# A change to a kernel

A Trainium2 kernel in Tile for eight cores. Each change is traced through the code before it is run; then its result is given, and at the end why.

## The inputs

From the reference program:

~~~python
D_MODEL = 2048
BATCH = 1
SEQ = 256
DEPTH = 2
N_A = DEPTH // 2
N_B = DEPTH - N_A
EXPAND = 2
D_INNER = EXPAND * D_MODEL
SSM_HEAD_DIM = 64
N_SSM_HEADS = D_INNER // SSM_HEAD_DIM
D_STATE = 128
N_GROUPS = 8
HEADS_PER_GROUP = N_SSM_HEADS // N_GROUPS
CONV_W = 4
CONV_DIM = D_INNER + 2 * N_GROUPS * D_STATE
IN_DIM = D_INNER + CONV_DIM + N_SSM_HEADS
CHUNK = 128
DIFF_HEAD_DIM = 64
N_DIFF_HEADS = D_MODEL // (2 * DIFF_HEAD_DIM)
Q_BLOCK = 128
NUM_BUCKETS = 32
MAX_DISTANCE = 128
D_FF = 4 * D_MODEL
NORM_EPS = 1e-6
kernel_name = "yoco_mamba2_diffattn_block"
~~~

The reference program's inputs, by name, type and shape, before any split over the cores:

~~~text
x: bfloat16 [1, 256, 2048]
a_in_proj: bfloat16 [1, 2048, 10304]
a_conv_w: bfloat16 [1, 4, 6144]
a_conv_b: bfloat16 [1, 6144]
a_dt_bias: bfloat16 [1, 64]
a_A_log: bfloat16 [1, 64]
a_D: bfloat16 [1, 64]
a_gate_norm_w: bfloat16 [1, 4096]
a_out_proj: bfloat16 [1, 4096, 2048]
kv_norm_w: bfloat16 [2048]
w_k: bfloat16 [2048, 2048]
w_v: bfloat16 [2048, 2048]
rel_bias: bfloat16 [32, 16]
b_w_q: bfloat16 [1, 2048, 2048]
b_lambda_q1: bfloat16 [1, 64]
b_lambda_k1: bfloat16 [1, 64]
b_lambda_q2: bfloat16 [1, 64]
b_lambda_k2: bfloat16 [1, 64]
b_subln_w: bfloat16 [1, 128]
b_out_proj: bfloat16 [1, 2048, 2048]
norm_pre_mix: bfloat16 [2, 2048]
norm_post_mix: bfloat16 [2, 2048]
norm_pre_mlp: bfloat16 [2, 2048]
norm_post_mlp: bfloat16 [2, 2048]
mlp_w1: bfloat16 [2, 2048, 8192]
mlp_w2: bfloat16 [2, 8192, 2048]
~~~

## The kernel

This version passes the check below. Parts that the changes do not touch are left out, as marked.

~~~python
import math
import ml_dtypes
import numpy as np
import concourse.bass as bass
import concourse.tile as tile
from concourse import mybir
BF = mybir.dt.bfloat16
F32 = mybir.dt.float32
ALU = mybir.AluOpType
ACT = mybir.ActivationFunctionType
AX = mybir.AxisListType
PSUM = bass.MemoryType.PSUM
DRAM = bass.MemoryType.DRAM
G = [list(range(8))]
EIGHT = ("core_a", "core_b", "hbm")
D = 2048
LAMBDA_INIT = 0.8 - 0.6 * math.exp(-0.3)
NEG = -1.0e30
def input_shard_spec():
    return {
        "a_dt_bias": (None, EIGHT),
        "a_A_log": (None, EIGHT),
# ... lines 23 to 33 left out
def _bucket(dist):
    n = np.maximum(dist, 0)
    nf = np.maximum(n, 1).astype(np.float32)
    large = 16 + (np.log(nf / np.float32(16)) / np.float32(math.log(8.0)) * np.float32(16)).astype(np.int32)
    return np.where(n < 16, n, np.minimum(large, 31))
def _constants():
    i = np.arange(128)
    eye = np.eye(128)
    perm = np.zeros((128, 128))
    upto = (i[:, None] <= i[None, :]).astype(np.float64)
    after = (i[:, None] > i[None, :]).astype(np.float64)
    hot = np.zeros((128, 512))
    m = np.arange(512)
# ... lines 47 to 52 left out
    spread[i // 16, i] = 1.0
    pack = np.concatenate([eye, perm, upto, after, spread, hot], axis=1).astype(ml_dtypes.bfloat16)
    same = (i[:, None] % 16 == i[None, :] % 16).astype(np.float32) / D
    return pack, np.concatenate([same, np.eye(128, dtype=np.float32), np.ones((128, 128), np.float32)], axis=1)
def kernel(tc, ins, outs):
    nc = tc.nc
    PE, V, S, P = nc.tensor, nc.vector, nc.scalar, nc.gpsimd
    out = outs[0]
    with (
        tc.tile_pool(name="w", bufs=26) as wp,
        tc.tile_pool(name="one", bufs=1) as one,
        tc.tile_pool(name="two", bufs=2) as two,
        tc.tile_pool(name="k1", bufs=12) as k1,
        tc.tile_pool(name="k2", bufs=8) as k2,
        tc.tile_pool(name="acc", bufs=3, space=PSUM) as acc,
        tc.tile_pool(name="zp", bufs=1, space=PSUM) as zp,
        tc.tile_pool(name="aux", bufs=4, space=PSUM) as aux,
        tc.tile_pool(name="dr", bufs=1, space=DRAM) as dr,
        tc.manual_schedule(engines={mybir.EngineType.PE, mybir.EngineType.DVE, mybir.EngineType.Activation, mybir.EngineType.Pool}),
    ):
        x_tok = [two.tile([128, D], BF, name="x_tok", tag="slots") for _ in range(2)]
        x = ins["x"][0]
        rows0 = one.tile([16, 128], BF, name="rows0")
        pk_np, fk_np = _constants()
        pk = one.tile([128, pk_np.shape[1]], BF, name="pk")
        same_t = one.tile([128, 128], F32, name="same_t")
        pk_d = nc.inline_tensor(pk_np, name="pk_c")
        ident, perm, upto, after, spread = (pk[:, 128 * n : 128 * n + 128] for n in range(5))
        hot = pk[0:33, 640:1152]
        same = same_t[:]
        rows = one.tile([128, 128], BF, name="rows")
        V.memset(rows[:], 0.0)
        def vec_rows(ap):
            return ap.rearrange("(j p) -> j p", p=128)
        def x_load(eng, c, h):
            eng.dma_start(out=x_tok[c][:, 1024 * h : 1024 * h + 1024], in_=x[128 * c : 128 * c + 128, 1024 * h : 1024 * h + 1024])
        x_load(nc.sync, 0, 0)
        half = one.tile([128, 8], F32, name="half")
        V.memset(half[:], -0.5)
        warm = one.tile([128, 8], F32, name="warm")
# ... lines 93 to 98 left out
        hp = one.tile([128, 3, 8], BF, name="hp")
# ... lines 100 to 105 left out
        P.dma_start(out=rows[96:100, :], in_=cw[:, bass.ds(gpid * 128 + 4096, 128)])
        P.dma_start(out=rows[100:104, :], in_=cw[:, bass.ds(gpid * 128 + 5120, 128)])
        win = ins["a_in_proj"][0].rearrange("(k p) n -> p k n", p=128)
        last_loads = []
        def load(dst, src, window):
            ins_ = nc.sync.dma_start(out=dst, in_=src)
            last_loads.append(ins_)
            if gate_on[0] is not None:
                tc.add_manual_dep(
                    ins_.ins,
                    gate_on[0].ins.name,
                    mybir.DependencyInfo(mybir.DependencyClass.Sync, mybir.DependencyReason.DATA),
                    reason="loads after the attention exchanges",
                )
            if len(last_loads) > window:
                tc.add_manual_dep(
# ... lines 122 to 129 left out
        def wt(shape, src):
            t = wp.tile([128] + shape, BF, tag="wt")
            n_tiles.append(t)
            w = 3
            if len(n_tiles) <= 15:
                load(t[:], src, 3)
            elif len(shape) == 1:
                h = shape[0] // 2
                load(t[:, 0:h], src[:, 0:h], w)
                load(t[:, h:], src[:, h:], w)
            else:
                h = shape[0] // 2
                load(t[:, 0:h, :], src[:, 0:h, :], w)
                load(t[:, h:, :], src[:, h:, :], w)
            return t
        P.dma_start(out=rows[104:108, :], in_=vec_rows(cb[bass.ds(gpid * 512, 512)]))
        P.dma_start(out=rows[108:109, :], in_=vec_rows(cb[bass.ds(gpid * 128 + 4096, 128)]))
        P.dma_start(out=rows[109:110, :], in_=vec_rows(cb[bass.ds(gpid * 128 + 5120, 128)]))
        wX = []
        for n in range(4):
            wX.append(wt([4, 512], win[:, 4 * n : 4 * n + 4, bass.ds(pid * 512 + 4096, 512)]))
            if n == 2:
                nc.sync.dma_start(out=pk[:, 128:512], in_=pk_d[:, 128:512])
                for i, k in enumerate(("a_dt_bias", "a_A_log", "a_D")):
                    nc.sync.dma_start(out=hp[:, i, :], in_=ins[k][0].partition_broadcast(128))
        wdt = one.tile([128, 16, 8], BF, name="wdt")
        load(wdt[:], win[:, :, bass.ds(pid * 8 + 10240, 8)], 3)
        wB = wt([16, 128], win[:, :, bass.ds(pid * 128 + 8192, 128)])
        wC = wt([16, 128], win[:, :, bass.ds(pid * 128 + 9216, 128)])
        wZ = [wt([4, 512], win[:, 4 * n : 4 * n + 4, bass.ds(pid * 512, 512)]) for n in range(4)]
        def late_params():
            q = P
            q.dma_start(out=rows[110:114, :], in_=vec_rows(ins["a_gate_norm_w"][0]))
            q.dma_start(out=rows[16:32, :], in_=vec_rows(ins["norm_pre_mlp"][0]))
            q.dma_start(out=rows[32:48, :], in_=vec_rows(ins["norm_pre_mlp"][1]))
            q.dma_start(out=rows[48:64, :], in_=vec_rows(ins["norm_pre_mix"][1]))
            q.dma_start(out=rows[64:80, :], in_=vec_rows(ins["kv_norm_w"]))
            q.dma_start(out=rows[114:115, :], in_=vec_rows(ins["b_subln_w"][0]))
            q.dma_start(out=pk[:, 512:640], in_=pk_d[:, 512:640])
            q.dma_start(out=pk[0:33, 640:1152], in_=pk_d[0:33, 640:1152])
            q.dma_start(out=same_t[:], in_=nc.inline_tensor(fk_np, name="fk_c")[:, 0:128])
            for n, (k, l) in enumerate((("norm_post_mix", 0), ("norm_post_mlp", 0), ("norm_post_mix", 1), ("norm_post_mlp", 1))):
                q.dma_start(out=post8[:, n, :], in_=ins[k][l].rearrange("(q f) -> q f", q=8))
            for c in range(2):
                q.dma_start(
                    out=x_own[:, c, :],
                    in_=x[bass.ds(gpid * 16 + 128 * c, 16), :].rearrange("i (q f) -> q i f", q=8),
                )
            q.dma_start(out=relb[0:32, :], in_=ins["rel_bias"][:, :])
            for n, k in enumerate(("b_lambda_q1", "b_lambda_k1", "b_lambda_q2", "b_lambda_k2")):
                q.dma_start(out=lam_in[:, n, :], in_=ins[k][0].partition_broadcast(128))
        post8 = one.tile([8, 4, 256], BF, name="post8")
        lam_in = one.tile([128, 4, 64], BF, name="lam_in")
        relb = one.tile([33, 2], BF, name="relb")
        V.memset(relb[:], 1.0)
        h_own = [one.tile([128, 256], F32, name=f"h_own{c}") for c in range(2)]
        x_own = one.tile([128, 2, 256], BF, name="x_own")
        def col_tiles(ap, rows_, cols, total):
            v = ap.rearrange("(k p) n -> p k n", p=128)
            nk = v.shape[1]
            return {
                (h, n): wt([rows_, cols], v[:, rows_ * h : rows_ * h + rows_, cols * n : cols * n + cols])
                for n in range(total // cols)
                for h in range(nk // rows_)
            }
        tO = col_tiles(ins["a_out_proj"][0], 4, 512, D)
        def wO(k, n):
            return tO[k // 4, n][:, k % 4, :]
        def w1_tiles(l, t, js, hs=(0, 1)):
            v = ins["mlp_w1"][l].rearrange("(k p) n -> p k n", p=128)
            for j in js:
                for h in hs:
                    t[h, j] = wt([8, 256], v[:, 8 * h : 8 * h + 8, 256 * j : 256 * j + 256])
            return lambda kb, n: t[kb // 8, n // 2][:, kb % 8, 128 * (n % 2) : 128 * (n % 2) + 128]
        def w2_tiles(l, t, ns):
            v = ins["mlp_w2"][l].rearrange("(k p) n -> p k n", p=128)
            for n in ns:
                for h in range(2):
                    t[h, n] = wt([4, 512], v[:, 4 * h : 4 * h + 4, 512 * n : 512 * n + 512])
            return lambda k, n: t[k // 4, n][:, k % 4, :]
        w1a, w2a = w1_tiles(0, {}, range(4)), w2_tiles(0, {}, range(4))
        def proj_weights(ap):
            v = ap.rearrange("(k p) n -> p k n", p=128)
            return [wt([8, 256], v[:, 8 * n : 8 * n + 8, :]) for n in range(2)]
        wv = proj_weights(ins["w_v"])
        wk = proj_weights(ins["w_k"])
        wq = proj_weights(ins["b_w_q"][0])
        tO2 = col_tiles(ins["b_out_proj"][0], 2, 1024, D)
        def wo2(k, n):
            return tO2[0, n // 2][:, k, 512 * (n % 2) : 512 * (n % 2) + 512]
        t1b, t2b = {}, {}
        w1_tiles(1, t1b, range(2))
        ones_f = one.tile([128, 128], F32, name="ones_f")
        V.memset(ones_f[:], 1.0)
        pcol = one.tile([128, 128], F32, name="pcol")
        raw = one.tile([128, 6, 259], BF, name="raw")
        V.memset(raw[:, :, 0:3], 0.0)
        def rsqrt(dst, src):
            P.tensor_tensor(dst, src, half[:, 0 : src.shape[1]], ALU.pow)
        def b8(ap, n):
            return ap.unsqueeze(2).broadcast_to([128, 8, n])
        pc_ps = aux.tile([128, 128], BF, tag="aux")
        PE.transpose(pc_ps[:, 0:16], rows0[:], ident[0:16, 0:16])
        V.tensor_copy(pcol[:, 0:16], pc_ps[:, 0:16])
        ident_f = one.tile([128, 128], F32, name="ident_f")
        xsq = two.tile([128, D], BF, name="xsq", tag="send")
        ss_x = one.tile([128, 2], F32, name="ss_x")
        hpf = one.tile([128, 3, 8], F32, name="hpf")
        negA = one.tile([128, 8], F32, name="negA")
        uTh = [two.tile([128, 8, 256], BF, name="uT", tag="every", bufs=4) for _ in range(2)]
        def uT(kb, tok=slice(0, 256)):
            return uTh[kb // 8][:, kb % 8, tok]
        for c in range(2):
            for g in range(4):
                ps = (aux if g % 2 else acc).tile([128, 4, 128], BF, tag="aux" if g % 2 else "acc")
                for j in range(4):
                    kb = 4 * g + j
                    PE.transpose(ps[:, j, :], x_tok[c][:, 128 * kb : 128 * kb + 128], ident)
                if g == 3 or (g == 1 and c == 1):
                    for j in range(4):
                        kb = 4 * g + j
                        S.mul(uT(kb, slice(128 * c, 128 * c + 128)), ps[:, j, :], pcol[:, kb : kb + 1])
                else:
                    V.tensor_tensor(
                        uTh[g // 2][:, 4 * (g % 2) : 4 * (g % 2) + 4, 128 * c : 128 * c + 128],
                        ps[:],
                        pcol[:, 4 * g : 4 * g + 4].unsqueeze(2).broadcast_to([128, 4, 128]),
                        ALU.mult,
                    )
        for c in range(2):
            S.activation(xsq[:], x_tok[c][:], ACT.Square, accum_out=ss_x[:, c : c + 1])
        V.tensor_copy(ident_f[:], ident)
        xps = [(zp if n == 3 else acc).tile([128, 512], F32, name="xps", tag="z" if n == 3 else "acc") for n in range(4)]
        def x_block(n):
            for c in range(2):
                for kb in range(4 * n, 4 * n + 4):
                    for ct in range(4):
                        PE.matmul(
                            xps[ct][:, 128 * c : 128 * c + 128],
                            lhsT=wX[n][:, kb % 4, 128 * ct : 128 * ct + 128],
                            rhs=uT(kb, slice(128 * c, 128 * c + 128)),
                            start=kb == 0 and c == 0,
                            stop=kb == 15 and c == 1,
                        )
        x_block(0)
        x_block(1)
        pc2 = aux.tile([128, 46], BF, tag="aux")
        PE.transpose(pc2[:], rows[64:110, :], ident[64:110, 64:110])
        V.tensor_scalar(ss_x[:], ss_x[:], 1.0 / D, 1e-6, ALU.mult, ALU.add)
        rs_x = one.tile([128, 2], F32, name="rs_x")
        rsqrt(rs_x[:], ss_x[:])
        V.tensor_copy(pcol[:, 80:110], pc2[:, 16:46])
        cdiag = one.tile([128, 24, 128], BF, name="cdiag")
        def make_cdiag(eng, lo, hi):
            eng.tensor_tensor(
                cdiag[:, lo:hi, :],
                ident.unsqueeze(1).broadcast_to([128, hi - lo, 128]),
                pcol[:, 80 + lo : 80 + hi].unsqueeze(2).broadcast_to([128, hi - lo, 128]),
                ALU.mult,
            )
        make_cdiag(V, 0, 8)
        make_cdiag(P, 8, 16)
        make_cdiag(P, 16, 24)
        dgs = []
        for c in range(2):
            dg = k1.tile([128, 128], F32, name="dg", tag="k1")
            V.tensor_scalar(dg[:], ident_f[:], rs_x[:, c : c + 1], None, ALU.mult)
            dgs.append(dg)
        V.tensor_copy(hpf[:], hp[:])
        S.activation(negA[:], hpf[:, 1, :], ACT.Exp)
        V.tensor_scalar(negA[:], negA[:], -1.0, None, ALU.mult)
        x_block(2)
        rs_ps = aux.tile([128, 256], F32, tag="aux")
        for c in range(2):
            PE.matmul(rs_ps[:, 128 * c : 128 * c + 128], lhsT=ones_f[:], rhs=dgs[c][:], start=True, stop=True)
        rs_bc = one.tile([128, 256], F32, name="rs_bc")
        V.tensor_copy(rs_bc[:], rs_ps[:])
        x_block(3)
        xbc = one.tile([128, 6, 256], BF, name="xbc")
        def tap_col(ct, t):
            return 4 * t + ct if ct < 4 else 4 * ct + t
        def conv_raw(ct, ps):
            V.tensor_tensor(raw[:, ct, 3:259], ps[:, 0:256], rs_bc[:], ALU.mult)
        def conv_pe(ct):
            cv = aux.tile([128, 256], F32, tag="aux")
            for t in range(4):
                PE.matmul(cv[:], lhsT=cdiag[:, tap_col(ct, t), :], rhs=raw[:, ct, t : t + 256], start=t == 0, stop=t == 3)
            S.activation(xbc[:, ct, :], cv[:], ACT.Silu, bias=pcol[:, 104 + ct : 105 + ct])
        for ct in range(4):
            conv_raw(ct, xps[ct])
        dt_ps = aux.tile([128, 2, 8], F32, tag="aux")
        for c in range(2):
            for kb in range(16):
                PE.matmul(dt_ps[:, c, :], lhsT=uT(kb, slice(128 * c, 128 * c + 128)), rhs=wdt[:, kb, :], start=kb == 0, stop=kb == 15)
        dtv = one.tile([128, 2, 8], F32, name="dtv")
        dta = one.tile([128, 2, 8], F32, name="dta")
        for c in range(2):
            V.scalar_tensor_tensor(dtv[:, c, :], dt_ps[:, c, :], rs_x[:, c : c + 1], hpf[:, 0, :], ALU.mult, ALU.add)
        V.scalar_tensor_tensor(dta[:], dtv[:], -1.0, dtv[:], ALU.mult, ALU.max)
        S.activation(dta[:], dta[:], ACT.Exp, scale=-1.0)
        S.activation(dta[:], dta[:], ACT.Ln, bias=1.0)
        V.scalar_tensor_tensor(dtv[:], dtv[:], 0.0, dta[:], ALU.max, ALU.add)
        av = one.tile([128, 2, 8], F32, name="av")
        ah = one.tile([128, 2, 8], BF, name="ah")
        al = one.tile([128, 2, 8], BF, name="al")
        for c in range(2):
            V.tensor_tensor(av[:, c, :], dtv[:, c, :], negA[:], ALU.mult)
        V.tensor_copy(ah[:], av[:])
        V.tensor_tensor(al[:], av[:], ah[:], ALU.subtract)
        R = [None] * 4
        def make_R(c, eng):
            for n, a in enumerate((ah, al)):
                r = k2.tile([128, 8, 128], BF, name="R", tag="k2")
                eng.tensor_tensor(r[:], upto.unsqueeze(1).broadcast_to([128, 8, 128]), b8(a[:, c, :], 128), ALU.mult)
                R[2 * c + n] = r
        def decay(c):
            sm = aux.tile([128, 2, 8], F32, tag="aux")
            for lh, n in ((upto, 0), (after, 1)):
                PE.matmul(sm[:, n, :], lhsT=lh, rhs=ah[:, c, :], start=True, stop=False)
                PE.matmul(sm[:, n, :], lhsT=lh, rhs=al[:, c, :], start=False, stop=True)
            ecum = two.tile([128, 2, 8], F32, name="ecum")
            E = k2.tile([128, 8, 128], BF, name="E", tag="k2")
            for hf in range(2):
                ps = aux.tile([128, 4, 128], F32, tag="aux")
                for n in range(2):
                    PE.matmul(ps[:], lhsT=after, rhs=R[2 * c + n][:, 4 * hf : 4 * hf + 4, :], start=n == 0, stop=n == 1)
                S.activation(E[:, 4 * hf : 4 * hf + 4, :], ps[:], ACT.Exp)
            S.activation(ecum[:], sm[:], ACT.Exp)
            return ecum, E
        def bc_proj(ct, w):
            ps = aux.tile([128, 256], F32, tag="aux")
            for kb in range(16):
                PE.matmul(ps[:], lhsT=w[:, kb, :], rhs=uT(kb), start=kb == 0, stop=kb == 15)
            conv_raw(ct, ps)
        dec = [None, None]
        MT = [None, None]
        cbms = [None, None]
        def cb_mask(c):
            tok = slice(128 * c, 128 * c + 128)
            cbp = aux.tile([128, 128], F32, tag="aux")
            PE.matmul(cbp[:], lhsT=xbc[:, 4, tok], rhs=xbc[:, 5, tok], start=True, stop=True)
            cbm = k1.tile([128, 128], BF, name="cbm", tag="k1")
            V.tensor_tensor(cbm[:], cbp[:], upto, ALU.mult)
            cbms[c] = cbm
        def mask_decay(c, eng):
            mt = k2.tile([128, 8, 128], BF, name="MT", tag="k2")
            eng.tensor_tensor(mt[:], dec[c][1][:], cbms[c][:].unsqueeze(1).broadcast_to([128, 8, 128]), ALU.mult)
            MT[c] = mt
        zps = [None, None]
        def z_block(c, kbs):
            for kb in kbs:
                if kb == 0:
                    zps[c] = (acc, zp)[c].tile([128, 512], F32, name="zps", tag=("acc", "z")[c])
                PE.matmul(
                    zps[c][:],
                    lhsT=uT(kb, slice(128 * c, 128 * c + 128)),
                    rhs=wZ[kb // 4][:, kb % 4, :],
                    start=kb == 0,
                    stop=kb == 15,
                )
        state = one.tile([128, 512], BF, name="state")
        ys = [None, None]
        xds = [None, None]
        def ssd_x(c):
            tok = slice(128 * c, 128 * c + 128)
            xt = aux.tile([128, 8, 64], BF, tag="aux")
            for ct in range(4):
                PE.transpose(xt[:, 2 * ct : 2 * ct + 2, :].rearrange("p a b -> p (a b)"), xbc[:, ct, tok], ident)
            xd = k1.tile([128, 8, 64], BF, name="xd", tag="k1")
            V.tensor_tensor(xd[:], xt[:], b8(dtv[:, c, :], 64), ALU.mult)
            xD = k1.tile([128, 8, 64], BF, name="xD", tag="k1")
            V.tensor_tensor(xD[:], xt[:], b8(hpf[:, 2, :], 64), ALU.mult)
            xds[c] = (xd, xD)
        def ssd_y(c):
            xd, xD = xds[c]
            y = acc.tile([128, 8, 64], F32, name="y", tag="acc")
            for r in range(8):
                PE.matmul(y[:, r, :], lhsT=MT[c][:, r, :], rhs=xd[:, r, :], start=r == 0, stop=r == 7)
            ys[c] = k2.tile([128, 8, 64], F32, name="yy", tag="k2")
            V.tensor_tensor(ys[c][:], y[:], xD[:], ALU.add)
        bts = k1.tile([128, 128], BF, name="bts", tag="k1")
        xw = k1.tile([128, 8, 64], BF, name="xw", tag="k1")
        def state_in():
            bt = aux.tile([128, 128], BF, tag="aux")
            PE.transpose(bt[:], xbc[:, 4, 0:128], ident)
            S.copy(bts[:], bt[:])
            P.tensor_tensor(xw[:], xds[0][0][:], b8(dec[0][0][:, 1, :], 64), ALU.mult)
        def state_mm():
            st = aux.tile([128, 512], F32, tag="aux")
            PE.matmul(st[:], lhsT=bts[:], rhs=xw[:], start=True, stop=True)
            S.copy(state[:], st[:])
        def y_inter():
            yi = aux.tile([128, 8, 64], F32, tag="aux")
            PE.matmul(yi[:], lhsT=xbc[:, 5, 128:256], rhs=state[:], start=True, stop=True)
            yy = k2.tile([128, 8, 64], F32, name="yy", tag="k2")
            V.tensor_tensor(yy[:], yi[:], b8(dec[1][0][:, 0, :], 64), ALU.mult)
            V.tensor_tensor(yy[:], yy[:], ys[1][:], ALU.add)
            ys[1] = yy
        ggs = [None, None]
        def gate(c):
            sz = k2.tile([128, 512], F32, name="sz", tag="k2")
            gg = k1.tile([128, 512], BF, name="gg", tag="k1")
            S.activation(sz[:], zps[c][:], ACT.Silu, scale=rs_x[:, c : c + 1])
            V.tensor_tensor(gg[:], sz[:], ys[c][:].rearrange("p a b -> p (a b)"), ALU.mult)
            ggs[c] = gg
        def param_cols():
            pc3 = aux.tile([128, 128], BF, tag="aux")
            PE.transpose(pc3[:], rows[:], ident)
            V.tensor_copy(pcol[:, 16:80], pc3[:, 16:80])
            V.tensor_copy(pcol[:, 110:114], pc3[:, 110:114])
            V.tensor_scalar(pcol[:, 114:115], pc3[:, 114:115], 1.0 - LAMBDA_INIT, None, ALU.mult)
        bc_proj(4, wB)
        make_R(0, V)
        late_params()
        conv_pe(0)
        conv_pe(1)
        bc_proj(5, wC)
        make_R(1, V)
        conv_pe(2)
        conv_pe(3)
        conv_pe(4)
        z_block(0, range(0, 2))
        conv_pe(5)
        z_block(0, range(2, 4))
        dec[0] = decay(0)
        cb_mask(0)
        z_block(0, range(4, 6))
        ssd_x(0)
        mask_decay(0, V)
        dec[1] = decay(1)
        z_block(0, range(6, 9))
        ssd_y(0)
        param_cols()
        state_in()
        cb_mask(1)
        z_block(0, range(9, 16))
        gate(0)
        ssd_x(1)
        mask_decay(1, P)
        state_mm()
        z_block(1, range(0, 4))
        wpost = one.tile([128, 4, 256], BF, name="wpost")
        class Exchange:
            def __init__(self, n, pieces=0, split=False):
                self.outs = [two.tile([128, 8, 256], BF, name="every", tag="every", bufs=4)[:] for _ in range(n)]
# ... lines 475 to 479 left out
                if pieces:
                    self.slots = two.tile([128, 8, 256], BF, name="slots", tag="slots")
                    w = 128 // pieces
                    self.outs += [self.slots[w * k : w * k + w, :, :] for k in range(pieces)]
                self.block = tc.collective(
                    replica_groups=G,
                    shared_outs=whole + ([self.slots[:]] if pieces else []),
                    sems=len(self.outs),
                )
                self.cc = self.block.__enter__()
                self.inc = []
            def broadcast(self, src, **how):
                i = len(self.inc)
                self.inc.append(self.cc.remote_dma_broadcast_einops(self.outs[i], src, remote_sem=self.cc.sems[i], **how))
            def gather(self, mine):
                self.broadcast(mine, repeat="R p f -> S p R f")
            def scatter(self, send):
                k, w = len(self.inc) - self.n, D // self.pieces
                self.broadcast(
                    send[:, w * k : w * k + w],
                    rearrange="R (S i) (q f) -> S (q i) R f",
                    sizes=dict(q=8 // self.pieces),
                )
            def wait(self, i):
                self.cc.wait_inc(self.cc.sems[i], self.inc[i], acquire=[self.outs[i]])
                if i == len(self.outs) - 1:
                    self.block.__exit__(None, None, None)
                return self.outs[i]
            def received(self):
                for k in range(self.pieces):
                    self.wait(self.n + k)
                return self.slots
        shared = [None]
        def transposed_psum(src):
            ps = aux.tile([128, 2, 128], BF, tag="aux")
            for b in range(2):
                PE.transpose(ps[:, b, :], src[:, 128 * b : 128 * b + 128], ident)
            return ps
        def weighted(ps, wcol):
            mine = k1.tile([128, 256], BF, name="mine", tag="k1")
            handed[0] = V.tensor_tensor(
                mine[:].rearrange("p (b q i) -> p b q i", b=2, q=8),
                ps[:].rearrange("p b (q i) -> p b q i", q=8),
                pcol[:, wcol : wcol + 16].rearrange("p (q b) -> p b q", b=2).unsqueeze(3).broadcast_to([128, 2, 8, 16]),
                ALU.mult,
            )
            return mine
        epsv = [one.tile([128, 1], F32, name=f"epsv{c}") for c in range(2)]
        hms = [one.tile([128, 1], F32, name=f"hms{c}") for c in range(2)]
        every = [None, None]
        def exchange(c, slots, n, pe_sum, then):
            yield
            ss = two.tile([128, 4], F32, name="ss")
            sq = k1.tile([128, 256], BF, name="sq", tag="k1")
            mw = k1.tile([128, 256], F32, name="mw", tag="k1")
            if pe_sum:
                ms_ = []
                for h in range(2):
                    m = aux.tile([128, 128], F32, name="msum", tag="aux")
                    for r in range(8):
                        handed[1] = PE.matmul(
                            m[:], lhsT=ident, rhs=slots[:, r, 128 * h : 128 * h + 128], start=r == 0, stop=r == 7
                        )
                    ms_.append(m)
# ... lines 544 to 546 left out
            else:
                m = k1.tile([128, 256], F32, name="m", tag="k1")
                V.tensor_reduce(m[:], slots[:].rearrange("p r f -> p f r"), AX.X, ALU.add)
                S.activation(sq[:], m[:], ACT.Square, accum_out=ss[:, 0:1])
                V.tensor_tensor(mw[:], m[:], wpost[:, n, :], ALU.mult)
            if then == "attn":
                yield
                square_mw(mw, ss)
                more_stats(c, mw, ss)
            elif then == "mlp1" and pe_sum:
                square_mw(mw, ss)
            yield
            ag = Exchange(2, 2 if c == 1 else 0) if then == "attn" else Exchange(1, 0, then == "final")
            ncol = 3 if then == "attn" else 1
            ps = aux.tile([128, 3], F32, tag="aux")
            PE.matmul(ps[:, 0:ncol], lhsT=same, rhs=ss[:, 0:ncol], start=True, stop=not pe_sum)
            if pe_sum:
                PE.matmul(ps[:, 0:1], lhsT=same, rhs=ss[:, 3:4], start=False, stop=True)
            ms = two.tile([128, 1], F32, name="ms")
            V.tensor_scalar(ms[:], ps[:, 0:1], epsv[c][:] if n in (1, 3) else 1e-6, None, ALU.add)
            r = two.tile([128, 1], F32, name="rr", bufs=4)
            rsqrt(r[:], ms[:])
            hb = k1.tile([128, 256], BF, name="hb", tag="k1")
            if then == "attn":
# ... lines 571 to 574 left out
                ms2 = two.tile([128, 1], F32, name="ms2")
                V.tensor_scalar(ms2[:], hms[c][:], 0.0, 1e-6, ALU.max, ALU.add)
                r2 = two.tile([128, 1], F32, name="r2")
                rsqrt(r2[:], ms2[:])
                yield
                V.scalar_tensor_tensor(h_own[c][:], mw[:], r[:], h_own[c][:], ALU.mult, ALU.add)
                yield
                V.tensor_scalar(hb[:], h_own[c][:], r2[:], None, ALU.mult)
# ... lines 583 to 590 left out
                if c == 1:
                    shared[0] = ag
                else:
                    ag.wait(1)
                yield
                return
            if then == "mlp1":
                yield
            V.scalar_tensor_tensor(hb[:], mw[:], r[:], h_own[c][:], ALU.mult, ALU.add)
            if then == "final":
                for k in range(2):
# ... lines 602 to 605 left out
                yield
                return
            yield
            ps = transposed_psum(hb)
            ag.gather(weighted(ps, 16 if then == "mlp0" else 32)[:])
            every[c] = ag.wait(0)
            if then == "mlp1":
# ... lines 613 to 615 left out
            more_stats(c, mw, ss)
            V.scalar_tensor_tensor(h_own[c][:], mw[:], r[:], h_own[c][:], ALU.mult, ALU.add)
            yield
            ps = aux.tile([128, 3], F32, tag="aux")
            PE.matmul(ps[:, 0:2], lhsT=same, rhs=ss[:, 1:3], start=True, stop=True)
            new_hms(c, pre_hms(c, ps, 0, ms), r)
            V.tensor_scalar(epsv[c][:], hms[c][:], 0.0, 1e-6, ALU.max, ALU.add)
            V.scalar_tensor_tensor(epsv[c][:], epsv[c][:], 1e-6, epsv[c][:], ALU.mult, ALU.mult)
            yield
        def square_mw(mw, ss):
            sq = k1.tile([128, 256], BF, name="sq", tag="k1")
            S.activation(sq[:], mw[:], ACT.Square, accum_out=ss[:, 2:3])
        def more_stats(c, mw, ss):
            hm = k1.tile([128, 256], BF, name="hm", tag="k1")
            V.tensor_tensor_reduce(hm[:], h_own[c][:], mw[:], 2.0, 0.0, ALU.mult, ALU.add, accum_out=ss[:, 1:2])
        def pre_hms(c, ps, col, ms):
            t = two.tile([128, 2], F32, name="hst")
            V.reciprocal(t[:, 1:2], ms[:])
            V.scalar_tensor_tensor(hms[c][:], ps[:, col + 1 : col + 2], t[:, 1:2], hms[c][:], ALU.mult, ALU.add)
            V.tensor_copy(t[:, 0:1], ps[:, col : col + 1])
            return t
        def new_hms(c, t, r):
            V.scalar_tensor_tensor(hms[c][:], t[:, 0:1], r[:], hms[c][:], ALU.mult, ALU.add)
        def ublk(ev, kb):
            b, q = kb % 2, kb // 2
            o = 16 * (8 * b + q)
            return ev[:, :, o : o + 16]
        sends = [None, None]
        def project_out(c, lhs, rhs, scale=None, pieces=1):
            send = two.tile([128, D], BF, name="send", tag="send")
            nk = len(lhs)
            blocks = ((0, 0, 512, S), (1, 0, 512, S if nk == 8 else V), (2, 0, 512, S), (3, 0, 256, S), (3, 256, 512, V))
            for n, lo, hi, eng in blocks:
                ps = acc.tile([128, 512], F32, tag="acc")
                for k in range(nk):
                    PE.matmul(ps[:, lo:hi], lhsT=lhs[k], rhs=rhs(k, n)[:, lo:hi], start=k == 0, stop=k == nk - 1)
                    if k % 2 == 1 and k != nk - 1 and (n < 3 or k % 4 == 3):
                        yield
                dst = send[:, 512 * n + lo : 512 * n + hi]
                if eng is V:
                    last = V.tensor_scalar(dst, ps[:, lo:hi], 1.0 if scale is None else scale, None, ALU.mult)
                else:
                    S.activation(dst, ps[:, lo:hi], ACT.Copy, scale=1.0 if scale is None else scale)
                if n == 1 and pieces == 2:
                    if shared[0] is None:
                        shared[0] = Exchange(0, 2)
                    shared[0].scatter(send)
                if hi == 512 and n == 3:
                    handed[2] = last
                    if shared[0] is None:
                        shared[0] = Exchange(0, 1)
                    shared[0].scatter(send)
# ... lines 668 to 673 left out
        def ssd_gT(c):
            gg = ggs[c]
            gT = k1.tile([128, 4, 128], BF, name="gT", tag="k1")
            for h in range(2):
                gt = acc.tile([128, 2, 128], BF, tag="acc")
                for k in range(2):
                    PE.transpose(gt[:, k, :], gg[:, 256 * h + 128 * k : 256 * h + 128 * k + 128], ident)
                V.tensor_tensor(
                    gT[:, 2 * h : 2 * h + 2, :],
                    gt[:],
                    pcol[:, 110 + 2 * h : 112 + 2 * h].unsqueeze(2).broadcast_to([128, 2, 128]),
                    ALU.mult,
                )
            junk = k1.tile([128, 512], BF, name="junk", tag="k1")
            ss = two.tile([128, 1], F32, name="gss")
            S.activation(junk[:], gg[:], ACT.Square, accum_out=ss[:])
            V.tensor_scalar(ss[:], ss[:], 1.0 / 512, 1e-5, ALU.mult, ALU.add)
            rg = two.tile([128, 1], F32, name="rg")
            rsqrt(rg[:], ss[:])
            gTs[c] = (gT, rg)
        def ssd_out(c):
            gT, rg = gTs[c]
            return project_out(c, [gT[:, k, :] for k in range(4)], wO, rg[:])
        hTs = [None, None]
        def mlp_up(c, w1):
            hT = k2.tile([128, 8, 128], BF, name="hT", tag="k2")
            hTs[c] = hT
            ev = every[c]
            for hf in range(2):
                ps = acc.tile([128, 4, 128], F32, tag="acc")
# ... lines 704 to 717 left out
                rl = k1.tile([128, 4, 128], BF, name="rl", tag="k1")
# ... lines 719 to 721 left out
        def mlp_down(c, w2, pieces=1):
            hT = hTs[c]
            return project_out(c, [hT[:, n, :] for n in range(8)], w2, None, pieces)
        bias_m = one.tile([128, 2, 256], BF, name="bias_m")
        nlam = one.tile([128, 1], F32, name="nlam")
        def post_weights(ns):
            for n in ns:
                ps = aux.tile([128, 256], F32, tag="aux")
                PE.matmul(ps[:], lhsT=spread[0:8, :], rhs=post8[:, n, :], start=True, stop=True)
                S.copy(wpost[:, n, :], ps[:])
        def own_rows():
            st = two.tile([128, 2], F32, name="xst")
            for c in range(2):
                P.tensor_copy(h_own[c][:], x_own[:, c, :])
                sq = k1.tile([128, 256], BF, name="sq", tag="k1")
                S.activation(sq[:], x_own[:, c, :], ACT.Square, accum_out=st[:, c : c + 1])
            return st
        def own_stats(st):
            ps = aux.tile([128, 2], F32, tag="aux")
            PE.matmul(ps[:], lhsT=same, rhs=st[:], start=True, stop=True)
            for c in range(2):
                S.copy(hms[c][:], ps[:, c : c + 1])
        tvs = []
        tbs = []
        def attention_setup():
            for hd in range(2):
                ps = aux.tile([128, 512], F32, tag="aux")
                PE.matmul(ps[:], lhsT=relb[:, hd : hd + 1].broadcast_to([33, 128]), rhs=hot, start=True, stop=True)
                tb = k1.tile([128, 512], BF, name="tb", tag="k1")
                S.copy(tb[:], ps[:])
                tbs.append(tb)
        def attention_setup1():
            for hd in range(2):
                tv = dr.tile([128, 512], BF, name=f"tv{hd}")
                P.dma_start(out=tv[:], in_=tbs[hd][:])
                tvs.append(tv)
        def attention_setup2():
            for hd in range(2):
                t0 = tvs[hd][:]
                P.dma_start(out=bias_m[:, hd, :], in_=bass.AP(t0.tensor, t0.offset + 127, [[511, 128], [1, 256]]))
            lf = one.tile([128, 4, 64], F32, name="lf")
            P.tensor_copy(lf[:], lam_in[:])
            lj = one.tile([128, 64], F32, name="lj")
            ls = one.tile([128, 2], F32, name="ls")
            for n in range(2):
                V.tensor_tensor_reduce(lj[:], lf[:, 2 * n, :], lf[:, 2 * n + 1, :], 1.0, 0.0, ALU.mult, ALU.add, accum_out=ls[:, n : n + 1])
            S.activation(ls[:], ls[:], ACT.Exp)
            V.scalar_tensor_tensor(nlam[:], ls[:, 1:2], -LAMBDA_INIT, ls[:, 0:1], ALU.add, ALU.subtract)
        kT = one.tile([128, 2, 256], BF, name="kT")
        vt = one.tile([128, 2, 256], BF, name="vt")
        qTs = [None, None]
        def attn_proj(c):
            kv, u = every[c]
            tok = slice(128 * c, 128 * c + 128)
            qT = k1.tile([128, 2, 128], BF, name="qT", tag="k1")
            vT = k1.tile([128, 2, 128], BF, name="vT", tag="k1")
            qTs[c] = qT
            for dst, ws, ev, sc in ((kT[:, :, tok], wk, kv, 1.0), (qT[:], wq, u, 0.125), (vT[:], wv, kv, 1.0)):
                ps = acc.tile([128, 2, 128], F32, tag="acc")
# ... lines 781 to 795 left out
            vp = aux.tile([128, 2, 128], BF, tag="aux")
# ... lines 797 to 800 left out
        def attn_core(c):
            qT = qTs[c]
            nk = 128 * (c + 1)
            E = k2.tile([128, 4, 256], BF, name="aE", tag="k2")
            mx = two.tile([128, 4], F32, name="mx")
            sm = two.tile([128, 4], F32, name="asm")
            rc = two.tile([128, 4], F32, name="arc")
            lgs = []
            for cc_ in range(2):
                lg = aux.tile([128, 2, 256], F32, name="lg", tag="aux")
# ... lines 811 to 818 left out
            def top(cc_):
                V.tensor_reduce(mx[:, 2 * cc_ : 2 * cc_ + 2], lgs[cc_][:, :, 0:nk], AX.X, ALU.max, negate=True)
            def exps(n):
                hd, cc_ = n // 2, n % 2
                m = 2 * cc_ + hd
                S.activation(E[:, n, 0:nk], lgs[cc_][:, hd, 0:nk], ACT.Exp, bias=mx[:, m : m + 1], accum_out=sm[:, n : n + 1])
# ... lines 825 to 838 left out
            def scales(hd):
                V.reciprocal(rc[:, 2 * hd : 2 * hd + 2], sm[:, 2 * hd : 2 * hd + 2])
                yield
                V.tensor_scalar(rc[:, 2 * hd + 1 : 2 * hd + 2], rc[:, 2 * hd + 1 : 2 * hd + 2], nlam[:], None, ALU.mult)
                a1 = k1.tile([128, 256], BF, name="a1", tag="k1")
                if c == 0 and hd == 0:
                    V.tensor_scalar(a1[:, 0:nk], E[:, 2 * hd, 0:nk], rc[:, 2 * hd : 2 * hd + 1], None, ALU.mult)
                else:
                    S.activation(a1[:, 0:nk], E[:, 2 * hd, 0:nk], ACT.Copy, scale=rc[:, 2 * hd : 2 * hd + 1])
                a1s.append(a1)
                yield
            def joined(hd):
                a1 = a1s[hd]
                V.scalar_tensor_tensor(a1[:, 0:nk], E[:, 2 * hd + 1, 0:nk], rc[:, 2 * hd + 1 : 2 * hd + 2], a1[:, 0:nk], ALU.mult, ALU.add)
# ... lines 853 to 862 left out
            o = acc.tile([128, 2, 128], F32, name="o", tag="acc")
            oj = k1.tile([128, 128], BF, name="oj", tag="k1")
            os_ = two.tile([128, 2], F32, name="os_")
            ro = two.tile([128, 2], F32, name="ro")
            on = k1.tile([128, 2, 128], BF, name="on", tag="k1")
            aTs = []
            for hd in range(2):
                tp = aux.tile([128, 2, 128], BF, tag="aux")
                for kc in range(c + 1):
                    PE.transpose(tp[:, kc, :], a1s[hd][:, 128 * kc : 128 * kc + 128], ident)
                aT = k1.tile([128, 2, 128], BF, name="aT", tag="k1")
# ... lines 874 to 883 left out
            oc = k1.tile([128, 2, 128], BF, name="oc", tag="k1")
# ... lines 885 to 889 left out
            tp = aux.tile([128, 2, 128], BF, tag="aux")
            for hd in range(2):
                PE.transpose(tp[:, hd, :], on[:, hd, :], ident)
            oT = k1.tile([128, 2, 128], BF, name="oT", tag="k1")
# ... lines 894 to 897 left out
        def attn_out(c):
            return project_out(c, [oTs[c][:, hd, :] for hd in range(2)], wo2, None, 2 if c == 0 else 1)
        def weave(main, side=None, plan=(), rest=True):
            plan = list(plan)
            u = 0
            for _ in main:
                u += 1
                while side is not None and plan and plan[0] <= u:
                    plan.pop(0)
                    next(side, None)
            if side is not None and rest:
                for _ in side:
                    pass
        def weave2(main, *sides):
            sides = [(g, list(p)) for g, p in sides]
            u = 0
            for _ in main:
                u += 1
                for g, p in sides:
                    while p and p[0] <= u:
                        p.pop(0)
                        next(g, None)
            for g, _ in sides:
                for _ in g:
                    pass
        def chain(*gens):
            for g in gens:
                yield from g()
        def keep_busy(n, cols=512):
            ps = aux.tile([128, cols], F32, name="busy", tag="aux")
            for _ in range(n):
                PE.matmul(ps[:], lhsT=ident, rhs=raw[:, 4:6, 0:256] if cols == 512 else ident, start=True, stop=True)
        def run(g):
            for _ in g:
                pass
# ... lines 933 to 950 left out
        def mlp0_setup():
            for n in range(16):
                if n == 0:
                    run(x1)
                if n == 4:
                    attention_setup1()
                if n == 15:
                    attention_setup2()
                yield
        def both(main, side):
            for _ in main:
                next(side, None)
                yield
        def steps(g, n):
            for _ in range(n):
                next(g, None)
        MLP_PLAN = (1, 7, 15, 18, 22)
        MLP_PLAN_A = (1, 7, 7, 13, 13, 13, 13, 14, 18, 18, 18)
# ... lines 969 to 1029 left out
        def late1():
            yield from c1
            yield from attn_out(1)
        def late2():
            yield from exchange(1, sends[1], 2, False, "mlp1")
# ... lines 1035 to 1048 left out
~~~

## The check

Each version is built for the chip and then run in the instruction-level simulator with its race detector on. The run must end, and the outputs must be finite and agree with the reference within bounds. A version can fail by a data race, a semaphore race, a deadlock, NaN or inf, wrong values, a read of memory that it has not written, or a refusal by the build. The simulator fills memory that was never written with NaN and refuses most reads of bytes that still belong to an earlier tile. Tile gives a tile its slot at its first write; tiles of one tag take their slots in the order in which the code first writes them, while other ready work may be reordered; a deadlock over slots is found when the kernel is built.

## Change 1, to the kernel above

~~~diff
--- before.py
+++ after.py
@@ -219,8 +219,8 @@
             return tO2[0, n // 2][:, k, 512 * (n % 2) : 512 * (n % 2) + 512]
         t1b, t2b = {}, {}
         w1_tiles(1, t1b, range(2))
-        ones_f = one.tile([128, 128], F32, name="ones_f")
-        V.memset(ones_f[:], 1.0)
+        ones = one.tile([128, 128], BF, name="ones")
+        V.memset(ones[:], 1.0)
         pcol = one.tile([128, 128], F32, name="pcol")
         raw = one.tile([128, 6, 259], BF, name="raw")
         V.memset(raw[:, :, 0:3], 0.0)
@@ -231,7 +231,6 @@
         pc_ps = aux.tile([128, 128], BF, tag="aux")
         PE.transpose(pc_ps[:, 0:16], rows0[:], ident[0:16, 0:16])
         V.tensor_copy(pcol[:, 0:16], pc_ps[:, 0:16])
-        ident_f = one.tile([128, 128], F32, name="ident_f")
         xsq = two.tile([128, D], BF, name="xsq", tag="send")
         ss_x = one.tile([128, 2], F32, name="ss_x")
         hpf = one.tile([128, 3, 8], F32, name="hpf")
@@ -258,7 +257,6 @@
                     )
         for c in range(2):
             S.activation(xsq[:], x_tok[c][:], ACT.Square, accum_out=ss_x[:, c : c + 1])
-        V.tensor_copy(ident_f[:], ident)
         xps = [(zp if n == 3 else acc).tile([128, 512], F32, name="xps", tag="z" if n == 3 else "acc") for n in range(4)]
         def x_block(n):
             for c in range(2):
@@ -279,44 +277,70 @@
         rs_x = one.tile([128, 2], F32, name="rs_x")
         rsqrt(rs_x[:], ss_x[:])
         V.tensor_copy(pcol[:, 80:110], pc2[:, 16:46])
-        cdiag = one.tile([128, 24, 128], BF, name="cdiag")
-        def make_cdiag(eng, lo, hi):
-            eng.tensor_tensor(
-                cdiag[:, lo:hi, :],
-                ident.unsqueeze(1).broadcast_to([128, hi - lo, 128]),
-                pcol[:, 80 + lo : 80 + hi].unsqueeze(2).broadcast_to([128, hi - lo, 128]),
+        cdiag = one.tile([128, 16, 128], BF, name="cdiag")
+        V.tensor_tensor(
+            cdiag[:, 0:8, :].rearrange("p (t c) i -> p t c i", c=2),
+            ident.unsqueeze(1).unsqueeze(1).broadcast_to([128, 4, 2, 128]),
+            pcol[:, 80:96].rearrange("p (t c) -> p t c", c=4)[:, :, 0:2].unsqueeze(3).broadcast_to([128, 4, 2, 128]),
+            ALU.mult,
+        )
+        P.tensor_tensor(
+            cdiag[:, 8:16, :],
+            ident.unsqueeze(1).broadcast_to([128, 8, 128]),
+            pcol[:, 96:104].unsqueeze(2).broadcast_to([128, 8, 128]),
+            ALU.mult,
+        )
+        rs_hl = one.tile([128, 2, 2], BF, name="rs_hl")
+        V.tensor_copy(rs_hl[:, 0, :], rs_x[:])
+        V.tensor_tensor(rs_hl[:, 1, :], rs_x[:], rs_hl[:, 0, :], ALU.subtract)
+        dgs = []
+        for n in range(2):
+            dg = k1.tile([128, 2, 128], BF, name="dg", tag="k1")
+            V.tensor_tensor(
+                dg[:],
+                ident.unsqueeze(1).broadcast_to([128, 2, 128]),
+                rs_hl[:, n, :].unsqueeze(2).broadcast_to([128, 2, 128]),
                 ALU.mult,
             )
-        make_cdiag(V, 0, 8)
-        make_cdiag(P, 8, 16)
-        make_cdiag(P, 16, 24)
-        dgs = []
-        for c in range(2):
-            dg = k1.tile([128, 128], F32, name="dg", tag="k1")
-            V.tensor_scalar(dg[:], ident_f[:], rs_x[:, c : c + 1], None, ALU.mult)
             dgs.append(dg)
         V.tensor_copy(hpf[:], hp[:])
         S.activation(negA[:], hpf[:, 1, :], ACT.Exp)
         V.tensor_scalar(negA[:], negA[:], -1.0, None, ALU.mult)
         x_block(2)
         rs_ps = aux.tile([128, 256], F32, tag="aux")
-        for c in range(2):
-            PE.matmul(rs_ps[:, 128 * c : 128 * c + 128], lhsT=ones_f[:], rhs=dgs[c][:], start=True, stop=True)
+        for n in range(2):
+            PE.matmul(rs_ps[:], lhsT=ones[:], rhs=dgs[n][:], start=n == 0, stop=n == 1)
         rs_bc = one.tile([128, 256], F32, name="rs_bc")
         V.tensor_copy(rs_bc[:], rs_ps[:])
         x_block(3)
         xbc = one.tile([128, 6, 256], BF, name="xbc")
         def tap_col(ct, t):
-            return 4 * t + ct if ct < 4 else 4 * ct + t
+            return 2 * t + ct if ct < 2 else 8 + 4 * (ct - 4) + t
         def conv_raw(ct, ps):
             V.tensor_tensor(raw[:, ct, 3:259], ps[:, 0:256], rs_bc[:], ALU.mult)
         def conv_pe(ct):
             cv = aux.tile([128, 256], F32, tag="aux")
             for t in range(4):
                 PE.matmul(cv[:], lhsT=cdiag[:, tap_col(ct, t), :], rhs=raw[:, ct, t : t + 256], start=t == 0, stop=t == 3)
+            conv_silu(ct, cv)
+        def conv_silu(ct, cv):
             S.activation(xbc[:, ct, :], cv[:], ACT.Silu, bias=pcol[:, 104 + ct : 105 + ct])
-        for ct in range(4):
+        def conv_taps(eng, ct):
+            cv = k1.tile([128, 256], F32, name="cv", tag="k1")
+            for t in range(4):
+                w = pcol[:, 80 + 4 * t + ct : 81 + 4 * t + ct]
+                if t == 0:
+                    eng.tensor_scalar(cv[:], raw[:, ct, 0:256], w, None, ALU.mult)
+                else:
+                    eng.scalar_tensor_tensor(cv[:], raw[:, ct, t : t + 256], w, cv[:], ALU.mult, ALU.add)
+            return cv
+        for ct in (3, 2, 0, 1):
             conv_raw(ct, xps[ct])
+        def bc_proj(ct, w):
+            ps = aux.tile([128, 256], F32, tag="aux")
+            for kb in range(16):
+                PE.matmul(ps[:], lhsT=w[:, kb, :], rhs=uT(kb), start=kb == 0, stop=kb == 15)
+            conv_raw(ct, ps)
         dt_ps = aux.tile([128, 2, 8], F32, tag="aux")
         for c in range(2):
             for kb in range(16):
@@ -328,6 +352,9 @@
         V.scalar_tensor_tensor(dta[:], dtv[:], -1.0, dtv[:], ALU.mult, ALU.max)
         S.activation(dta[:], dta[:], ACT.Exp, scale=-1.0)
         S.activation(dta[:], dta[:], ACT.Ln, bias=1.0)
+        cv3 = conv_taps(P, 3)
+        cv2 = conv_taps(V, 2)
+        bc_proj(4, wB)
         V.scalar_tensor_tensor(dtv[:], dtv[:], 0.0, dta[:], ALU.max, ALU.add)
         av = one.tile([128, 2, 8], F32, name="av")
         ah = one.tile([128, 2, 8], BF, name="ah")
@@ -336,12 +363,10 @@
             V.tensor_tensor(av[:, c, :], dtv[:, c, :], negA[:], ALU.mult)
         V.tensor_copy(ah[:], av[:])
         V.tensor_tensor(al[:], av[:], ah[:], ALU.subtract)
-        R = [None] * 4
+        R = [None] * 2
         def make_R(c, eng):
-            for n, a in enumerate((ah, al)):
-                r = k2.tile([128, 8, 128], BF, name="R", tag="k2")
-                eng.tensor_tensor(r[:], upto.unsqueeze(1).broadcast_to([128, 8, 128]), b8(a[:, c, :], 128), ALU.mult)
-                R[2 * c + n] = r
+            R[c] = k2.tile([128, 8, 128], BF, name="R", tag="k2")
+            eng.tensor_tensor(R[c][:], upto.unsqueeze(1).broadcast_to([128, 8, 128]), b8(ah[:, c, :], 128), ALU.mult)
         def decay(c):
             sm = aux.tile([128, 2, 8], F32, tag="aux")
             for lh, n in ((upto, 0), (after, 1)):
@@ -351,16 +376,10 @@
             E = k2.tile([128, 8, 128], BF, name="E", tag="k2")
             for hf in range(2):
                 ps = aux.tile([128, 4, 128], F32, tag="aux")
-                for n in range(2):
-                    PE.matmul(ps[:], lhsT=after, rhs=R[2 * c + n][:, 4 * hf : 4 * hf + 4, :], start=n == 0, stop=n == 1)
+                PE.matmul(ps[:], lhsT=after, rhs=R[c][:, 4 * hf : 4 * hf + 4, :], start=True, stop=True)
                 S.activation(E[:, 4 * hf : 4 * hf + 4, :], ps[:], ACT.Exp)
             S.activation(ecum[:], sm[:], ACT.Exp)
             return ecum, E
-        def bc_proj(ct, w):
-            ps = aux.tile([128, 256], F32, tag="aux")
-            for kb in range(16):
-                PE.matmul(ps[:], lhsT=w[:, kb, :], rhs=uT(kb), start=kb == 0, stop=kb == 15)
-            conv_raw(ct, ps)
         dec = [None, None]
         MT = [None, None]
         cbms = [None, None]
@@ -438,19 +457,17 @@
             V.tensor_copy(pcol[:, 16:80], pc3[:, 16:80])
             V.tensor_copy(pcol[:, 110:114], pc3[:, 110:114])
             V.tensor_scalar(pcol[:, 114:115], pc3[:, 114:115], 1.0 - LAMBDA_INIT, None, ALU.mult)
-        bc_proj(4, wB)
+        bc_proj(5, wC)
         make_R(0, V)
         late_params()
+        conv_pe(4)
+        conv_silu(2, cv2)
         conv_pe(0)
         conv_pe(1)
-        bc_proj(5, wC)
+        conv_silu(3, cv3)
         make_R(1, V)
-        conv_pe(2)
-        conv_pe(3)
-        conv_pe(4)
-        z_block(0, range(0, 2))
         conv_pe(5)
-        z_block(0, range(2, 4))
+        z_block(0, range(0, 4))
         dec[0] = decay(0)
         cb_mask(0)
         z_block(0, range(4, 6))
~~~

### Trace

1. Hunks in order.
 - `ones_f` (F32) becomes `ones` (BF). `ident_f` and its copy go.
 - `cdiag` shrinks from 24 to 16 blocks. V builds 0:8 through a 4-D view; P builds 8:16.
 - `rs_hl` [128,2,2] BF is new. `dg` becomes two k1 tiles [128,2,128] BF. `rs_ps` becomes one two-matmul group over 256 columns.
 - `tap_col` is renumbered. `conv_silu` is split out of `conv_pe`. `conv_taps` adds F32 k1 tiles `cv`, one on P and one on V. `conv_raw` runs in the order 3, 2, 0, 1.
 - `bc_proj` moves up, and `bc_proj(4, wB)` is called before the end of the dt chain.
 - `R` keeps only the `ah` half, so k2 loses two tiles and `decay` loses a matmul per half.
 - The call sequence at the end is reordered.

2. Removed names. Every printed read of `ones_f`, `ident_f` and `make_cdiag` is inside changed lines. The left-out lines are described as untouched parts, and nothing printed reads the old names afterwards. `fk_np` is still loaded only in columns 0:128 into `same_t`, which does not change.

3. Does the split sum still give the row scale? `rs_hl[:, 0, :]` is the bf16 high part and `rs_hl[:, 1, :]` is `rs_x` minus it, rounded. For n=0, dg[k,c,i] = ident[k,i]·hi[k,c]. With `ones` as lhsT, column 128c+i of `rs_ps` sums over k to hi[i,c]. n=1 adds lo[i,c]. The remaining error is near 2^-17 relative, far below the bf16 rounding of `raw`. The values agree.

4. Accumulation bits for `rs_ps`. `start=n == 0` covers all 256 fp32 columns (1 KiB of one bank) and sets their bits; n=1 has start False and adds on the same columns. The Trainium skill's PSUM page describes this as the ordinary first_mm chain. The out is 2-D [128,256] against a 3-D rhs [128,2,128]; the printed `keep_busy` already pairs a 2-D `ps[:]` with `raw[:, 4:6, 0:256]`, so that operand form exists. lhsT and rhs are both BF.

5. Diagonal indices. The V build: `pcol[:, 80:96]` as (t c) with c=4, cut to 0:2, gives column 80+4t+c at cdiag index 2t+c.
 - ct=0, t=0: index 0, column 80.
 - ct=1, t=2: `tap_col` gives 5, and index 5 is t=2, c=1, column 89; the old formula 4t+ct gives 80+9=89.
 - ct=1, t=3: index 7, column 93.
 - ct=4, t=0: index 8, column 96. ct=5, t=3: 8+4+3=15, column 103; the old 4·5+3=23 gives 103.
 The last P block is 15, inside 16. `rows[96:100]` and `rows[100:104]` hold the B and C taps, copied to pcol 96:104 by `pcol[:, 80:110] <- pc2[:, 16:46]`, which precedes both builds.
 The three free dims of the V operand match the number in `weighted`, also a `V.tensor_tensor` with a broadcast last dim.

6. Direct taps. For t, `w` is column 80+4t+ct: ct=3 reads 83, 87, 91, 95; ct=2 reads 82, 86, 90, 94. These are the columns the old diagonals took for the same ct and t. The input is `raw[:, ct, t : t + 256]`; t=3 ends at 259, the tile's end. Columns 0:3 come from the memset, 3:259 from `conv_raw(ct, ...)`, called earlier for both. cv is fully written at t=0 before t=1 reads it. The bias is still 104+ct in `conv_silu`. Numerically, F32 accumulation replaces PSUM accumulation.

7. Is the P chain ordered? Each step reads and writes the same `cv`, so Tile's tracked dependencies order the steps. `raw` arrives from V through Tile's tracked dependency. All P operands are SBUF: `raw`, `pcol`, `cv`. The rule that GpSimd cannot touch PSUM is kept, since `xps[3]` is read by V, not P.

8. Are `eng.tensor_scalar` and `eng.scalar_tensor_tensor` legal on P with a [128,1] pointer scalar? The printed passing code uses P for `tensor_tensor`, `tensor_copy` and DMAs; `scalar_tensor_tensor` appears only on V. The Trainium skill states neither support nor a ban for this pair on GpSimd; its elementwise remarks concern speed. This question stays open as the leading build risk. On V, both SBUF inputs, `raw` and `cv`, start at partition 0, so the different-quadrant case does not arise.

9. k1 slots, 12, by first write: dg, dg, cv3, cv2, cbm0, xd0, xD0, bts, xw, cbm1, gg0, xd1; the thirteenth, xD1, takes the first dg's slot, free once the `rs_ps` group has run long before. The next takers reuse the second dg, then cv2 and cv3, whose last readers are `conv_silu(2, cv2)` and `conv_silu(3, cv3)` on S, traced before `decay(0)`. No k1 cycle appears. A cv is 256·4 = 1024 bytes, the same as `mw`, so the slot size does not grow.

10. k2 slots, 8: R0, R1, E0, MT0, E1, yy0, sz0, MT1, then later tiles. The old list had four R tiles first, so pressure falls. `R[c]` is written by `make_R(0)` and `make_R(1)` before `decay(0)` and `decay(1)` read it.

11. aux, 4 slots, and in-order engines. The sequence is rs_ps, dt_ps, B ps, C ps, cv(4), cv(0), cv(1), cv(5), z excluded. dt_ps is freed by V's two `scalar_tensor_tensor` reads. B ps is freed by V's `conv_raw(4)`, behind V's cv2 chain, which needs only `raw` and pcol. C ps needs V's `conv_raw(5)`, after `dtv` and `av`; those need `dta` from S's Exp and Ln, which precede every Silu on S. S then takes Silu 4, 2, 0, 1, 3, 5. Silu 3 waits for P, whose queue ahead of the taps holds the cdiag build and earlier small work. `late_params` comes after the taps on P, so no P item ahead of them depends on S's later Silu. No cycle closes.

12. PSUM accumulators: xps 0..2 in acc and 3 in zp. The new read order 3, 2, 0, 1 only changes which is released first; `z_block(0, ...)` takes its acc slot at kb=0, after all four V reads are traced, and V's reads wait only on x_block(3) and `rs_bc`.

13. Does any reader of `xbc` now run ahead of a writer? `cb_mask(0)` needs ct 4 and 5: `conv_pe(4)` and `conv_pe(5)` precede it. `ssd_x(0)` needs ct 0..3: Silu 2, 0, 1, 3 all precede it. `late_params` rewrites `rows[64:80]`, which pc2's transpose read earlier in trace order; its place relative to pc2 is unchanged.

14. Dropping `al` from R. E is exp of a segment sum of `ah` only. Each term errs by at most about 2^-9 relative and every term has one sign, so a sum of -1 is off by at most about 0.002, and for large sums the exponential is already small. Since x·exp(-x) peaks at 0.37, the absolute error in E is below about 0.001, and E is stored in bf16 anyway. `ecum` keeps both halves, so the slight mismatch between state decay and E stays at that size. Values should hold within bf16-scale bounds.

15. Weighing. Indices, values, slots and order all close on printed lines. The riskiest new access is P's in-place `cv` chain over `raw[:, 3, ...]`; its data is closed by `for ct in (3, 2, 0, 1): conv_raw(...)` before it and by `conv_silu(3, cv3)` after it. What is left is a build refusal of `scalar_tensor_tensor` on GpSimd, which no printed line or skill statement settles; loss of precision ranks below that. The forecast is a pass, with H as the main alternative.

Verdict before the run: it passes the check (chance of passing: 66 in 100).

### Result

The version was refused by the build.

~~~text
ValueError: I-553: Engine Pool is invalid for TensorScalarPtr instruction. Must be DVE. A scalar_tensor_tensor runs only on the Vector engine (DVE), and the compiler refuses the program. Use nc.vector.scalar_tensor_tensor
~~~

## Trying a fix

Step 8 left this open as the leading build risk. `cv3 = conv_taps(P, 3)` sends `eng.scalar_tensor_tensor` to Pool, and I-553 refuses that DVE-only form. Pool can keep ct 3 through `tensor_tensor`, which it already runs with broadcast operands; no other printed P call uses the refused form.

~~~diff
--- before.py
+++ after.py
@@ -328,7 +328,13 @@
         def conv_taps(eng, ct):
             cv = k1.tile([128, 256], F32, name="cv", tag="k1")
+            tap = k1.tile([128, 256], F32, name="tap", tag="k1") if eng is P else None
             for t in range(4):
                 w = pcol[:, 80 + 4 * t + ct : 81 + 4 * t + ct]
-                if t == 0:
+                if eng is P:
+                    part = cv if t == 0 else tap
+                    eng.tensor_tensor(part[:], raw[:, ct, t : t + 256], w.broadcast_to([128, 256]), ALU.mult)
+                    if t > 0:
+                        eng.tensor_tensor(cv[:], cv[:], tap[:], ALU.add)
+                elif t == 0:
                     eng.tensor_scalar(cv[:], raw[:, ct, 0:256], w, None, ALU.mult)
                 else:
~~~

Pool now issues four products and three adds, all `tensor_tensor` on SBUF from partition 0, so no refused form remains. The F32 `tap` takes 1024 bytes, no larger than `cv`, and one more of 12 k1 slots; both dg tiles are spent before xd1 and xD1 need slots. A fault hidden behind the refusal, in precision or in left-out lines, is the remaining risk. Chance of passing: 84 in 100.

The patched version passed the check.

The run confirms that the build accepts the Pool taps as `tensor_tensor` instructions and that the values hold; the patched version was not run on a chip. The patch cures the fault for the check, adds no order beyond the data flow, and keeps ct 3 on Pool. It costs three more Pool instructions and one k1 tile. Pool's t=0 `tensor_scalar` is replaced too, so the two runs do not show whether Pool would have accepted it.

## Why change 1 failed

The deciding rule comes from the message: a `scalar_tensor_tensor` runs only on the Vector engine. With `eng` as P, the steps t=1, 2 and 3 each issued one, while the twin call `conv_taps(V, 2)` issues them where they are allowed. Before the change, ct 3 went through `conv_pe(3)`, whose taps are matmuls on TensorE, so no such instruction existed for Pool.

On a chip. The build refuses this version, so no program exists and nothing reaches a chip.

The trace in hindsight. Step 8 raised the right question and named the right instruction, but left it open, and step 15 forecast a pass over it. The printed kernel gave a hint but no proof: the printed compute instructions that it issues on `P` are `tensor_tensor` or `tensor_copy`, and every printed `scalar_tensor_tensor` is on `V`. An instruction that no printed line issues on that engine deserved the higher weight. The refusing rule itself had to be known from the tools.

Step 9 counts correctly for the refused version: `state_in` follows `ssd_x(0)`, and `gate(0)` precedes `ssd_x(1)`, so xD1 is the thirteenth tile. In the patched version `tap` makes xd1 the thirteenth and xD1 the fourteenth, and they take the slots of the two dg tiles.

Step 14 states its bound too small. A bf16 value has eight significant bits, so rounding errs by up to about 2^-8 relative, not 2^-9; a sum of -1 can be off by about 0.004, and E by about 0.0014. The refusal does not depend on this, and the patched version passed with that loss of precision in it.

To carry over. When a change passes an engine as a parameter, check each instruction in the helper against what that engine accepts; a `scalar_tensor_tensor` handed to `nc.gpsimd` is refused by the build, while a `tensor_tensor` with `ALU.mult` and a broadcast operand, as in the patch, is accepted there.
